# Layer with gated linear attention, pooling, memory attention and routed experts

A Trainium2 kernel in raw Bass, and a series of changes to it. Each change is traced through the code, then its result is given.

The kernel takes 320 tokens, in tiles of 128, 128 and 64, through gated linear attention, pooling, memory attention and a mixture of 32 experts with four choices per token. Each engine runs its own instruction stream, and semaphores alone order them over one SBUF arena and the eight PSUM banks of `ps`. Before the experts, `Jobs` gives each PSUM result a number: its bank is that number modulo 8, readers wait on the count `filled`, and the PE waits on `freed` before it refills a bank. In the expert part the PE gathers up to 64 tokens per expert, forms the up and down products and scatters them back with `combine`, while ACT empties banks and the DVE adds into `acc`. A loop under `overflowing` runs further blocks of 64 slots when an expert has more tokens than the first block holds.

## The inputs

The reference program's inputs, by name, type and shape:

~~~text
x_prompt: float32 [1, 256, 1024]
x_sample: float32 [1, 64, 1024]
mem_prompt: float32 [1, 256, 1024]
state_gla: float32 [1, 1, 4, 64, 128]
state_pool: float32 [1, 1, 15, 512]
cache_mem_k: float32 [1, 1, 256, 4, 256]
cache_mem_v: float32 [1, 1, 256, 4, 256]
norm_mix: float32 [1, 1024]
w_in: float32 [1, 1024, 2064]
w_gate: float32 [1, 16, 256]
b_gate: float32 [1, 256]
gla_gain: float32 [1, 512]
pool_w: float32 [1, 4, 128, 128]
pool_scale: float32 [1, 512]
w_out: float32 [1, 1024, 1024]
norm_mem_q: float32 [1, 1024]
norm_mem_kv: float32 [1, 1024]
w_mq: float32 [1, 1024, 1024]
w_mk: float32 [1, 1024, 1024]
w_mv: float32 [1, 1024, 1024]
w_mo: float32 [1, 1024, 1024]
norm_moe: float32 [1, 1024]
w_router: float32 [1, 1024, 32]
b_router: float32 [1, 32]
w_up: float32 [1, 32, 1024, 2048]
b_up: float32 [1, 32, 2048]
w_down: float32 [1, 32, 1024, 1024]
b_down: float32 [1, 32, 1024]
norm_final: float32 [1024]
~~~

## The kernel

This version passes the check below. Parts that the changes do not touch are left out, as marked.

~~~python
from contextlib import ExitStack, contextmanager
import concourse.bass as bass
from concourse import mybir
F32 = mybir.dt.float32
I32 = mybir.dt.int32
ALU = mybir.AluOpType
ACT = mybir.ActivationFunctionType
AX = mybir.AxisListType
P = 128
D = 1024
KT = D // P
LP, LS = 256, 64
NT = LP + LS
TILES = [(0, 128), (128, 128), (256, 64)]
HEADS, DK, DV = 4, 64, 128
KW, GW = HEADS * DK, HEADS * DV
RANK = 16
CHUNK = 64
NCH = NT // CHUNK
POOL = 512
BUF = 15
UP_P, UP_S = BUF + LP, BUF + LS
UPAD = UP_P + UP_S
NMEM, AH, AHD = 256, 4, 256
E = 32
DFF = 1024
SLOTS = 64
NBLK = NT // SLOTS
EPS = 1e-6
COL = dict(q=0, k=KW, v=2 * KW, g=2 * KW + GW, r=2 * KW + 2 * GW, u=2 * KW + 2 * GW + RANK)
class Jobs:
    def __init__(self, table):
        self.job, self.order, count = {}, [], {"A": 0, "D": 0}
        for n, (name, last) in enumerate(table):
            count[last] += 1
            self.job[name] = (n, last, count[last])
            self.order.append((last, count[last]))
    def bank(self, name):
        return self.job[name][0] % 8
    def filled_at(self, name):
        return self.job[name][0] + 1
    def freed_at(self, name):
        return self.job[name][1:]
    def occupant_before(self, name):
        n = self.job[name][0]
        return self.order[n - 8] if n >= 8 else None
# ... lines 47 to 77 left out
def build(nc, a, o):
    J = Jobs(job_table())
    with ExitStack() as ctx:
        sems = {}
        def S(name):
            if name not in sems:
                sems[name] = ctx.enter_context(nc.semaphore(name))
            return sems[name]
        ps = ctx.enter_context(nc.psum_tensor("ps", [P, 8, 512], F32))
        nwords = 40960 + 12248
        arena = ctx.enter_context(nc.sbuf_tensor("arena", [P, nwords], F32))
        def reg(at, n):
            assert at + n <= nwords
            return arena[:, at:at + n]
# ... lines 92 to 96 left out
        def take(n):
            nonlocal c
            r = reg(c, n); c += n
            return r
# ... lines 101 to 163 left out
        def takeA(n):
            nonlocal at
            r = reg(at, n); at += n
            return r
# ... lines 168 to 174 left out
        AT = takeA(1536).rearrange("p (i h t) -> p i h t", i=3, h=4)
# ... lines 176 to 202 left out
        Y = reg(x_at + 1024, 512)
        U = reg(XT_at, 1024)
        lin = reg(XT_at + 1024, 512).rearrange("p (k s) -> p k s", k=KT)
        XG = reg(XT_at + 1536, 512)
        XTe = reg(XT_at + 2048, 512).rearrange("p (q h s) -> p q h s", q=4, h=2)
        OH = reg(OH_at, 384).rearrange("p (i s) -> p i s", i=3)
        GT = reg(GT_at, NT)
# ... lines 210 to 225 left out
        def took(eng, name):
            eng.wait_ge(filled, J.filled_at(name))
        def has(eng, name):
            last, n = J.freed_at(name)
            eng.wait_ge(freed[last], n)
        def bank(name, n=512, rows=P):
            return ps[0:rows, J.bank(name), 0:n]
        PAIRS = E // 2
        def up_src(e):
            src = a["w_up"][0]
            src = src[bass.ds(e, 1)] if not isinstance(e, int) else src[e:e + 1]
            return src.rearrange("a (k p) f -> p (a k) f", p=P)
        def down_src(e):
            src = a["w_down"][0]
            src = src[bass.ds(e, 1)] if not isinstance(e, int) else src[e:e + 1]
            return src.rearrange("a (k p) f -> p (a k) f", p=P)
        def over_experts(eng, one):
            one(0, 0, 0, True, False)
            one(1, 1, 0, False, False)
            with eng.Fori(1, PAIRS - 1) as i:
                for h in range(2):
                    one(i * 2 + h, h, i, False, False)
            one(E - 2, 0, PAIRS - 1, False, False)
            one(E - 1, 1, PAIRS - 1, False, True)
        @contextmanager
        def overflowing(eng):
            eng.wait_ge(S("overflow"), 1)
            with eng.If(eng.value_load(over_i[0:1, 0:1], min_val=0, max_val=1) > 0):
                yield
        def moe_sync(sp):
            def one(e, h, pair, first, last):
                if isinstance(e, int) and e + 2 >= E:
                    return
                sp.wait_ge(S("up_done"), e + 1)
                for c_ in range(4):
                    sp.dma_start((upA, upB)[h][:, 2 * c_:2 * c_ + 2, :], up_src(e + 2)[:, 2 * c_:2 * c_ + 2, :]
                                 ).then_inc(S(f"up{'AB'[h]}_in{c_}"), 16)
            over_experts(sp, one)
            sp.wait_ge(S("up_done"), E - 1)
            sp.wait_ge(S("down_done"), E)
            with overflowing(sp):
                with sp.Fori(0, E) as e:
                    sp.wait_ge(S("up_done"), E + e * (NBLK - 1))
                    for c_ in range(4):
                        sp.dma_start(upA[:, 2 * c_:2 * c_ + 2, :], up_src(e)[:, 2 * c_:2 * c_ + 2, :]
                                     ).then_inc(S(f"upA_in{c_}"), 16)
                    sp.wait_ge(S("down_done"), E + e * (NBLK - 1))
                    for c_ in range(2):
                        sp.dma_start(wdn[:, 4 * c_:4 * c_ + 4, :], down_src(e)[:, 4 * c_:4 * c_ + 4, :]
                                     ).then_inc(S(f"down_in{c_}"), 16)
                sp.wait_ge(S("up_done"), E * NBLK)
            sp.dma_start(nfinal, a["norm_final"].rearrange("(a d) -> a d", a=1).broadcast_to([P, D])).then_inc(S("nf_in"), 16)
            for i, (t0, n) in enumerate(TILES):
                sp.wait_ge(S("y"), i + 1)
                dst = o["y_p"][0, t0:t0 + n, :] if i < 2 else o["y_s"][0]
                sp.dma_start(dst, acc[0:n, i, :]).then_inc(S("y_out"), 16)
            sp.wait_ge(S("y_out"), 48)
            sp.wait_ge(S("k_out"), 16)
            sp.wait_ge(S("v_out"), 16)
            sp.wait_ge(S("states_out"), 32)
            sp.wait_ge(S("hist_out"), 32)
        def gather(pe, at_bank):
            for i in range(3):
                for hd in range(2):
                    ins = pe.matmul(ps[64 * hd:64 * hd + 64, at_bank, :], OH[:, i, 0:SLOTS],
                                    Hm[:, i, 512 * hd:512 * hd + 512], start=(i == 0), stop=(i == 2))
            return ins
        def gather_turn(pe, at_bank):
            for q in range(4):
                ins = pe.transpose(ps[:, at_bank, 128 * q:128 * q + 128], XG[:, 128 * q:128 * q + 128], ident[:, :])
            return ins
        def slots_turn(pe, at_bank, e):
            for i, (t0, n) in enumerate(TILES):
                pe.transpose(ps[:, at_bank, t0:t0 + n], OH[0:n, i, :], ident[0:n, 0:n])
            for i in range(3):
                g = Gm[:, i, e:e + 1] if isinstance(e, int) else Gm[:, i, bass.ds(e, 1)]
                ins = pe.matmul(ps[:, at_bank, NT:NT + 1], OH[:, i, :], g, start=(i == 0), stop=(i == 2))
            return ins
        def up_product(pe, w, k0, nk):
            for k in range(k0, k0 + nk):
                for n_ in range(2):
                    for half in range(2):
                        ins = pe.matmul(ps[64 * half:64 * half + 64, n_, :], XTe[:, k % 4, k // 4, :],
                                        w[:, k, 1024 * half + 512 * n_:1024 * half + 512 * n_ + 512],
                                        start=(k == 0), stop=(k == KT - 1))
            return ins
        def up_turn(pe, f0, nf):
            for f in range(f0, f0 + nf):
                ins = pe.transpose(ps[:, 2 + f // 4, 128 * (f % 4):128 * (f % 4) + 128], U[:, 128 * f:128 * f + 128],
                                   ident[:, :])
            return ins
        def down_product(pe, k0, nk):
            for k in range(k0, k0 + nk):
                for n_ in range(2):
                    ins = pe.matmul(ps[64 * n_:64 * n_ + 64, 6, :], lin[:, k, :],
                                    wdn[:, k, 512 * n_:512 * n_ + 512], start=(k == 0), stop=(k == KT - 1))
            return ins
        def combine(pe, i, at_bank=4):
            t0, n = TILES[i]
            for n_ in range(2):
                ins = pe.matmul(ps[0:n, at_bank + n_, :], GT[64 * n_:64 * n_ + 64, t0:t0 + n], Y[64 * n_:64 * n_ + 64, :],
                                start=True, stop=True)
            return ins
        def down_bias(pe, i):
            t0, n = TILES[i]
            for n_ in range(2):
                ins = pe.matmul(ps[0:n, 4 + n_, :], GtT[:, t0:t0 + n], bdrow[:, 512 * n_:512 * n_ + 512],
                                start=True, stop=True)
            return ins
        def moe_tensor(pe):
            has(pe, "GT"), has(pe, "rank")
            pe.wait_ge(S("slots"), 1)
            pe.wait_ge(S("Hm"), 3)
            pe.wait_ge(S("moe_zero"), 2)
            gather(pe, 6).then_inc(S("gathered"), 1)
            pe.wait_ge(S("gather_read"), 1)
            gather_turn(pe, 7).then_inc(S("gather_turned"), 1)
            def one(e, h, pair, first, last):
                pe.wait_ge(S("tokens_in"), e + 1)
                slots_turn(pe, 7, e).then_inc(S("slots_turned"), 1)
                if not first:
                    pe.wait_ge(S("up_read"), e)
                for c_ in range(4):
                    pe.wait_ge(S(f"up{'AB'[h]}_in{c_}"), (pair + 1) * 16)
                    ins = up_product(pe, (upA, upB)[h], 2 * c_, 2)
                ins.then_inc(S("up_done"), 1)
                if first:
                    pe.wait_ge(S("bdown_in"), 16)
                else:
                    pe.wait_ge(S("y_read"), e)
                    pe.wait_ge(S("combined"), e * 3)
                (down_bias if first else combine)(pe, 0).then_inc(S("combine"), 1)
                if not last:
                    pe.wait_ge(S("slots"), e + 2)
                    gather(pe, 6).then_inc(S("gathered"), 1)
                pe.wait_ge(S("combined"), e * 3 + 1)
                (down_bias if first else combine)(pe, 1).then_inc(S("combine"), 1)
                pe.wait_ge(S("up_read"), e + 1)
                if not first:
                    pe.wait_ge(S("act"), e)
                up_turn(pe, 0, 4)
                pe.wait_ge(S("combined"), e * 3 + 2)
                up_turn(pe, 4, 4).then_inc(S("up_turned"), 1)
                (down_bias if first else combine)(pe, 2).then_inc(S("combine"), 1)
                if not last:
                    pe.wait_ge(S("gather_read"), e + 2)
                    pe.wait_ge(S("slots_read"), e + 1)
                    gather_turn(pe, 7).then_inc(S("gather_turned"), 1)
                pe.wait_ge(S("act"), e + 1)
                for c_ in range(2):
                    pe.wait_ge(S(f"down_in{c_}"), (e + 1) * 16)
                    ins = down_product(pe, 4 * c_, 4)
                ins.then_inc(S("down_done"), 1)
            over_experts(pe, one)
            for i in range(3):
                if i == 0:
                    pe.wait_ge(S("y_read"), E)
                    pe.wait_ge(S("slots_read"), E)
                pe.wait_ge(S("combined"), E * 3 + i)
                combine(pe, i).then_inc(S("combine"), 1)
            pe.wait_ge(S("combined"), E * 3 + 3)
            with overflowing(pe), pe.Fori(0, E) as e:
                for b in range(1, NBLK):
                    n = E + e * (NBLK - 1) + (b - 1)
                    pe.wait_ge(S("slots"), n + 1)
                    slots_turn(pe, 7, e).then_inc(S("slots_turned"), 1)
                    gather(pe, 6).then_inc(S("gathered"), 1)
                    pe.wait_ge(S("slots_read"), n + 1)
                    pe.wait_ge(S("gather_read"), n + 1)
                    gather_turn(pe, 7).then_inc(S("gather_turned"), 1)
                    pe.wait_ge(S("tokens_in"), n + 1)
                    for c_ in range(4):
                        if b == 1:
                            pe.wait_ge(S(f"upA_in{c_}"), (PAIRS + 1 + e) * 16)
                        ins = up_product(pe, upA, 2 * c_, 2)
                    ins.then_inc(S("up_done"), 1)
                    pe.wait_ge(S("up_read"), n + 1)
                    up_turn(pe, 0, KT).then_inc(S("up_turned"), 1)
                    pe.wait_ge(S("act"), n + 1)
                    for c_ in range(2):
                        if b == 1:
                            pe.wait_ge(S(f"down_in{c_}"), (E + 1 + e) * 16)
                        ins = down_product(pe, 4 * c_, 4)
                    ins.then_inc(S("down_done"), 1)
                    pe.wait_ge(S("y_read"), n + 1)
                    for i in range(3):
                        combine(pe, i, 4 - 2 * i).then_inc(S("combine"), 1)
        def moe_act(act):
            act.wait_ge(S("gathered"), 1)
            act.activation(XG[:, :], ps[:, 6, :], ACT.Copy).then_inc(S("gather_read"), 1)
            def one(e, h, pair, first, last):
                act.wait_ge(S("up_done"), e + 1)
                act.activation(U[:, :], ps[:, 0:2, :].rearrange("p b f -> p (b f)"), ACT.Copy).then_inc(S("up_read"), 1)
                if not last:
                    act.wait_ge(S("gathered"), e + 2)
                    act.activation(XG[:, :], ps[:, 6, :], ACT.Copy).then_inc(S("gather_read"), 1)
                act.wait_ge(S("combine"), e * 3 + 3)
                act.wait_ge(S("slots_turned"), e + 1)
                act.activation(gate_col, ps[:, 7, NT:NT + 1], ACT.Copy).then_inc(S("gate_col"), 1)
                act.activation(GT[:, :], ps[:, 7, 0:NT], ACT.Copy).then_inc(S("slots_read"), 1)
                act.wait_ge(S("glu"), e * 2 + 2)
                act.activation(sg, glu, ACT.Sigmoid, scale=1.702).then_inc(S("sigmoid"), 1)
                act.wait_ge(S("gate_col"), e + 1)
                act.wait_ge(S("down_done"), e + 1)
                act.activation(Y[:, :], ps[:, 6, :], ACT.Copy, scale=gate_col).then_inc(S("y_read"), 1)
                if not last:
                    for c_ in range(2):
                        act.dma_start(wdn[:, 4 * c_:4 * c_ + 4, :], down_src(e + 1)[:, 4 * c_:4 * c_ + 4, :]
                                      ).then_inc(S(f"down_in{c_}"), 16)
            over_experts(act, one)
            with overflowing(act), act.Fori(0, E) as e:
                for b in range(1, NBLK):
                    n = E + e * (NBLK - 1) + (b - 1)
                    act.wait_ge(S("slots_turned"), n + 1)
                    act.activation(gate_col, ps[:, 7, NT:NT + 1], ACT.Copy).then_inc(S("gate_col"), 1)
                    act.activation(GT[:, :], ps[:, 7, 0:NT], ACT.Copy).then_inc(S("slots_read"), 1)
                    act.wait_ge(S("gathered"), n + 1)
                    act.activation(XG[:, :], ps[:, 6, :], ACT.Copy).then_inc(S("gather_read"), 1)
                    act.wait_ge(S("up_done"), n + 1)
                    act.activation(U[:, :], ps[:, 0:2, :].rearrange("p b f -> p (b f)"), ACT.Copy).then_inc(S("up_read"), 1)
                    act.wait_ge(S("glu"), n * 2 + 2)
                    act.activation(sg, glu, ACT.Sigmoid, scale=1.702).then_inc(S("sigmoid"), 1)
                    act.wait_ge(S("gate_col"), n + 1)
                    act.wait_ge(S("down_done"), n + 1)
                    act.activation(Y[:, :], ps[:, 6, :], ACT.Copy, scale=gate_col).then_inc(S("y_read"), 1)
            for i, (t0, n) in enumerate(TILES):
                act.wait_ge(S("acc_done"), 1)
                act.activation(wide2[0:n, :], acc[0:n, i, :], ACT.Square, accum_out=ss2[0:n, 3 + i:4 + i]).then_inc(S("ssq3"), 1)
                act.wait_ge(S("meansq3"), i + 1)
                act.activation(rs2[0:n, i:i + 1], rs2[0:n, i:i + 1], ACT.Sqrt).then_inc(S("root3"), 1)
        def moe_dve(dve):
            def slots(e, block=0):
                for i in range(3):
                    r = rankx[:, i, e:e + 1] if isinstance(e, int) else rankx[:, i, bass.ds(e, 1)]
                    ins = dve.tensor_scalar(OH[:, i, :], iota[:, :], float(SLOTS * block), r, ALU.add, ALU.is_equal)
                return ins
            def swiglu(e, n, down_done):
                u = ps[:, 2:4, :].rearrange("p b (k s) -> p (b k) s", s=P)
                be = bupT[:, e, :] if isinstance(e, int) else bupT[:, bass.ds(e, 1), :].rearrange("p e f -> p (e f)")
                dve.tensor_tensor(glu, u[:, :, 0:SLOTS], be[:, 0:8].unsqueeze(2).broadcast_to([P, KT, SLOTS]),
                                  ALU.add).then_inc(S("glu"), 1)
                if down_done is not None:
                    dve.wait_ge(S("down_done"), down_done)
                dve.tensor_tensor(lin, u[:, :, SLOTS:P], be[:, 8:16].unsqueeze(2).broadcast_to([P, KT, SLOTS]),
                                  ALU.add).then_inc(S("lin"), 1)
                dve.wait_ge(S("glu"), n * 2 + 1)
                dve.tensor_scalar(glu, glu, 7.0, None, ALU.min).then_inc(S("glu"), 1)
                dve.wait_ge(S("lin"), n * 3 + 1)
                dve.tensor_scalar(lin, lin, 7.0, -7.0, ALU.min, ALU.max).then_inc(S("lin"), 1)
                dve.wait_ge(S("glu"), n * 2 + 2)
                dve.wait_ge(S("lin"), n * 3 + 2)
                dve.scalar_tensor_tensor(lin, lin, 1.0, glu, ALU.add, ALU.mult).then_inc(S("lin"), 1)
                dve.wait_ge(S("lin"), n * 3 + 3)
                dve.wait_ge(S("sigmoid"), n + 1)
                dve.tensor_tensor(lin, lin, sg, ALU.mult).then_inc(S("act"), 1)
            def tokens():
                g = g_moe.rearrange("p (h q) -> p q h", h=2).unsqueeze(3).broadcast_to([P, 4, 2, SLOTS])
                return dve.tensor_tensor(XTe, ps[:, 7, :].rearrange("p (q h s) -> p q h s", q=4, h=2), g, ALU.mult)
            dve.wait_ge(S("rankx"), 3)
            slots(0).then_inc(S("slots"), 1)
            dve.tensor_reduce(nover, rankx.rearrange("p i e -> p (i e)"), AX.X, ALU.max).then_inc(S("rank_max"), 1)
            dve.wait_ge(S("gather_turned"), 1)
            tokens().then_inc(S("tokens_in"), 1)
            def one(e, h, pair, first, last):
                dve.wait_ge(S("slots_turned"), e + 1)
                if not last:
                    slots(e + 1).then_inc(S("slots"), 1)
                def combined(i):
                    dve.wait_ge(S("combine"), e * 3 + i + 1)
                    n = TILES[i][1]
                    dve.tensor_tensor(acc[0:n, i, :], ps[0:n, 4:6, :].rearrange("p b f -> p (b f)"), acc[0:n, i, :],
                                      ALU.add).then_inc(S("combined"), 1)
                combined(0)
                combined(1)
                dve.wait_ge(S("up_turned"), e + 1)
                swiglu(e, e, None if first else e)
                combined(2)
                if not last:
                    dve.wait_ge(S("gather_turned"), e + 2)
                    dve.wait_ge(S("up_done"), e + 1)
                    tokens().then_inc(S("tokens_in"), 1)
            over_experts(dve, one)
            dve.wait_ge(S("nover"), 1)
            dve.tensor_scalar(over_i, small[:, 131:132], float(SLOTS) - 0.5, None, ALU.is_gt).then_inc(S("overflow"), 1)
            for i, (t0, n) in enumerate(TILES):
                dve.wait_ge(S("combine"), E * 3 + i + 1)
                dve.tensor_tensor(acc[0:n, i, :], ps[0:n, 4:6, :].rearrange("p b f -> p (b f)"), acc[0:n, i, :],
                                  ALU.add).then_inc(S("combined"), 1)
            with overflowing(dve), dve.Fori(0, E) as e:
                for b in range(1, NBLK):
                    n = E + e * (NBLK - 1) + (b - 1)
                    slots(e, b).then_inc(S("slots"), 1)
                    dve.wait_ge(S("gather_turned"), n + 1)
                    tokens().then_inc(S("tokens_in"), 1)
                    dve.wait_ge(S("up_turned"), n + 1)
                    swiglu(e, n, None)
                    for i, (t0, rows) in enumerate(TILES):
                        dve.wait_ge(S("combine"), n * 3 + i + 1)
                        dve.tensor_tensor(acc[0:rows, i, :], ps[0:rows, 4 - 2 * i:6 - 2 * i, :].rearrange("p b f -> p (b f)"),
                                          acc[0:rows, i, :], ALU.add).then_inc(S("combined"), 1)
                dve.wait_ge(S("combined"), n * 3 + 3)
            dve.tensor_copy(all_in[:, :], nover[:, :]).then_inc(S("acc_done"), 1)
            for i, (t0, n) in enumerate(TILES):
                dve.wait_ge(S("ssq3"), i + 1)
                dve.tensor_scalar(rs2[0:n, i:i + 1], ss2[0:n, 3 + i:4 + i], 1.0 / D, EPS, ALU.mult, ALU.add).then_inc(S("meansq3"), 1)
                dve.wait_ge(S("root3"), i + 1)
                dve.reciprocal(rs2[0:n, i:i + 1], rs2[0:n, i:i + 1]).then_inc(S("rstd3"), 1)
                dve.wait_ge(S("rstd3"), i + 1)
                dve.wait_ge(S("nf_in"), 16)
# ... lines 535 to 538 left out
        def _(sp):
            def load(dst, src, name):
                sp.dma_start(dst, src).then_inc(S(name), 16)
            win = a["w_in"][0].rearrange("(k p) f -> p k f", p=P)
            def wcols(w, c0, n):
                return w[0].rearrange("(k p) f -> p k f", p=P)[:, :, c0:c0 + n]
            def wrows(w, k0, n):
                return w[0].rearrange("(k p) f -> p k f", p=P)[:, k0:k0 + n, :]
            load(mem[:, :, :], a["mem_prompt"][0].rearrange("(i p) d -> p i d", p=P), "mem_in")
            for i in range(4):
                load(wmk[:, 2 * i:2 * i + 2, :], wrows(a["w_mk"], 2 * i, 2), f"wmk_in{i}")
            load(xtok[:, 0:2, :], a["x_prompt"][0].rearrange("(i p) d -> p i d", p=P), "x_in")
            load(xtok[0:LS, 2, :], a["x_sample"][0], "xs_in")
            for i in range(4):
                load(wmv[:, 2 * i:2 * i + 2, :], wrows(a["w_mv"], 2 * i, 2), f"wmv_in{i}")
            load(w_qk, win[:, :, 0:2 * KW], "wqk_in")
            load(w_v, win[:, :, COL["v"]:COL["v"] + GW], "wv_in")
            load(w_u, win[:, :, COL["u"]:COL["u"] + POOL], "wu_in")
            load(w_g, win[:, :, COL["g"]:COL["g"] + GW], "wg_in")
            has(sp, "K3")
            load(Ks[:, :, :], a["cache_mem_k"][0, 0].rearrange("(i p) h d -> p i (h d)", p=P), "ks_in")
            has(sp, "V3")
            load(Vs[:, :, :], a["cache_mem_v"][0, 0].rearrange("(i p) h d -> p i (h d)", p=P), "vs_in")
            for i in range(4):
                load(wsq[:, i], wcols(a["w_out"], 256 * i, 256), f"wout_in{i}")
            has(sp, "g3")
            load(poolw, a["pool_w"][0].rearrange("g c d -> c g d"), "poolw_in")
            has(sp, "oT3")
            sp.wait_ge(S("hist_out"), 32)
            for i in range(4):
                load(upA[:, 2 * i:2 * i + 2, :], a["w_up"][0, 0].rearrange("(k p) f -> p k f", p=P)[:, 2 * i:2 * i + 2, :], f"upA_in{i}")
            for i in range(4):
                has(sp, f"out{2 * i + 1}")
                load(wsq[:, i], wcols(a["w_mq"], 256 * i, 256), f"wmq_in{i}")
            for i in range(4):
                has(sp, f"mq{2 * i + 1}")
                load(wsq[:, i], wcols(a["w_mo"], 256 * i, 256), f"wmo_in{i}")
            has(sp, "PV4")
            sp.wait_ge(S("v_out"), 16)
            sp.wait_ge(S("states_out"), 32)
            for i in range(4):
                load(upB[:, 2 * i:2 * i + 2, :], a["w_up"][0, 1].rearrange("(k p) f -> p k f", p=P)[:, 2 * i:2 * i + 2, :], f"upB_in{i}")
            has(sp, "mo7")
            for i in range(2):
                load(wdn[:, 4 * i:4 * i + 4, :], a["w_down"][0, 0].rearrange("(k p) f -> p k f", p=P)[:, 4 * i:4 * i + 4, :], f"down_in{i}")
            moe_sync(sp)
        @block.gpsimd
        def _(pool):
# ... lines 587 to 589 left out
            pool.memset(below[:, :], 1.0).then_inc(S("const0"), 1)
            pool.memset(small[:, :], 0.0).then_inc(S("const0"), 1)
            pool.memset(smallrows[:, :], 0.0).then_inc(S("const0"), 1)
            pool.wait_ge(S("const0"), 6)
# ... lines 594 to 596 left out
            for name, n in (("norm_mix", 8), ("norm_mem_q", 8), ("norm_mem_kv", 8), ("norm_moe", 8),
                            ("gla_gain", 4), ("pool_scale", 4)):
                pool.dma_start(smallrows[r:r + n, :], a[name][0].rearrange("(k p) -> k p", p=P)).then_inc(S("vec_in"), 16)
                r += n
            pool.dma_start(buprow[0:E, :], a["b_up"][0]).then_inc(S("bup_in"), 16)
            pool.dma_start(wr_col, a["w_in"][0].rearrange("(k p) f -> p k f", p=P)[:, :, COL["r"]:COL["r"] + RANK]).then_inc(S("wr_in"), 16)
            pool.dma_start(wgate[0:RANK, :], a["w_gate"][0]).then_inc(S("wgate_in"), 16)
# ... lines 604 to 608 left out
            pool.affine_select(out=below[:, :], in_=below[:, :], compare_op=ALU.is_gt, fill=0.0, base=0,
                               pattern=[[1, P]], channel_multiplier=-1).then_inc(S("const2"), 1)
            pool.iota(iota[:, :].bitcast(I32), [[0, 2], [1, SLOTS]], 0, 0).then_inc(S("const2"), 1)
            pool.memset(rT[0:32, :], 1.0).then_inc(S("rT_ones"), 1)
            pool.memset(upad[:, :, 0:BUF], 0.0).then_inc(S("upad_zero"), 1)
# ... lines 614 to 637 left out
            for j in range(4):
# ... lines 639 to 642 left out
                pool.tensor_tensor(dst[:, j:4, off:UPAD], src[:, j:4, off:UPAD], src[:, j:4, 0:UPAD - off],
                                   ALU.add).then_inc(S("window"), 1)
                steps += 1
                if j == 0:
# ... lines 647 to 673 left out
            pool.wait_ge(S("k_out"), 16)
            pool.memset(Hm[64:P, 2, :], 0.0).then_inc(S("moe_zero"), 1)
            pool.wait_ge(S("moe_zero"), 1)
            pool.memset(gpad[:, :, :], 0.0).then_inc(S("moe_zero"), 1)
            pool.dma_start(bdrow, a["b_down"][0]).then_inc(S("bdown_in"), 16)
# ... lines 679 to 682 left out
            def copy(dst, src, name=None, scale=1.0):
                i = act.activation(dst, src, ACT.Copy, scale=scale)
                return i
            def free(ins, name):
                assert J.freed_at(name) == ("A", free.n + 1), name
                free.n += 1
                ins.then_inc(freed["A"], 1)
# ... lines 690 to 714 left out
            def gained(k):
                has(act, f"xT{k}")
                if k == 0:
                    has(act, "bup")
                act.activation(gxT[:, k, :], xT[:, k, :], ACT.Copy, scale=g_mix[:, k:k + 1]).then_inc(S("gx"), 1)
# ... lines 720 to 828 left out
        def _(dve):
            def free(ins, name):
                assert J.freed_at(name) == ("D", free.n + 1), (name, free.n)
                free.n += 1
                ins.then_inc(freed["D"], 1)
# ... lines 834 to 934 left out
            dve.wait_ge(S("g_exp"), 1)
            dve.tensor_scalar(sgT_e, sgT_e, 1.0, None, ALU.add).then_inc(S("silu"), 1)
            dve.wait_ge(S("silu"), 1)
            dve.reciprocal(sgT_e, sgT_e).then_inc(S("silu"), 1)
            dve.wait_ge(S("silu"), 2)
            dve.tensor_tensor(sgT_f, sgT_f, sgT_e, ALU.mult).then_inc(S("silu"), 1)
# ... lines 941 to 947 left out
            for i, (t0, n) in enumerate(TILES):
                dve.wait_ge(S("o_sq"), i + 1)
                dve.tensor_reduce(sso[0:n, i, :], osq[0:n, i, :].rearrange("p (h e) -> p h e", h=4), AX.X,
                                  ALU.add).then_inc(S("o_sum"), 1)
            dve.wait_ge(S("o_sum"), 3)
            dve.tensor_scalar(small[:, 22:34], small[:, 10:22], 1.0 / DV, EPS, ALU.mult, ALU.add).then_inc(S("meansq_o"), 1)
            dve.wait_ge(S("root_o"), 1)
            dve.reciprocal(small[:, 22:34], small[:, 22:34]).then_inc(S("rstd_o"), 1)
            dve.wait_ge(S("rstd_o"), 1)
            for i, (t0, n) in enumerate(TILES):
# ... lines 958 to 968 left out
            def queries(k):
                took(dve, f"mq{k}")
                free(dve.tensor_tensor(aqT[:, k, :], bank(f"mq{k}", NT), rstdb[:, :], ALU.mult), f"mq{k}")
            took(dve, "rms1")
            free(dve.tensor_scalar(rstdb[:, :], bank("rms1", NT), 1.0 / D, EPS, ALU.mult, ALU.add), "rms1")
            dve.wait_ge(S("root1"), 1)
            dve.reciprocal(rstdb[:, :], rstdb[:, :]).then_inc(S("rstd1"), 1)
            dve.wait_ge(S("rstd1"), 1)
            for k in range(KT):
# ... lines 978 to 988 left out
            for j in range(6):
                has(dve, f"s{j}")
                n = P if j < 4 else 64
                c0 = (j // 2) * 4 + 2 * (j % 2)
                dve.reciprocal(rinv[0:n, c0:c0 + 2], rs[0:n, c0:c0 + 2]).then_inc(S("rinv"), 1)
                dve.wait_ge(S("rinv"), j + 1)
                for h2 in range(2):
                    h = 2 * (j % 2) + h2
                    v_ = probs_p[:, j // 2, h, :] if j < 4 else probs_s[0:64, h, :]
                    dve.tensor_scalar(v_, v_, rinv[0:n, c0 + h2:c0 + h2 + 1], None, ALU.mult).then_inc(S("probs"), 1)
            for h in range(4):
                took(dve, f"PT{h}")
# ... lines 1001 to 1008 left out
            dve.wait_ge(S("ssq2"), 3)
            dve.tensor_scalar(rs2[:, :], ss2[:, 0:3], 1.0 / D, EPS, ALU.mult, ALU.add).then_inc(S("meansq2"), 1)
            dve.wait_ge(S("root2"), 1)
            dve.reciprocal(rs2[:, :], rs2[:, :]).then_inc(S("rstd2"), 1)
            dve.wait_ge(S("rstd2"), 1)
            took(dve, "router")
            for i, (t0, n) in enumerate(TILES):
                ins = dve.scalar_tensor_tensor(logit[0:n, i, :], ps[0:n, J.bank("router"), 32 * i:32 * i + 32],
                                               rs2[0:n, i:i + 1], brout[0:n, :], ALU.mult, ALU.add)
            free(ins, "router")
            has(dve, "router")
            dve.wait_ge(S("moe_zero"), 2)
            for i, (t0, n) in enumerate(TILES):
                dve.max(top8[0:n, i, :], logit[0:n, i, :]).then_inc(S("max8"), 1)
            dve.memset(rankx[64:P, 2, :], -1.0)
            dve.memset(Gm[64:P, 2, :], 0.0)
            dve.memset(sel[64:P, 2, :], 0.0).then_inc(S("max8"), 1)
            dve.wait_ge(S("max8"), 4)
            dve.tensor_scalar(nt1[:, :], top8[:, :, 0], -1.0, None, ALU.mult).then_inc(S("top"), 1)
            for i, (t0, n) in enumerate(TILES):
                dve.max_index(topi[0:n, i, :], top8[0:n, i, :], logit[0:n, i, :]).then_inc(S("top_at"), 1)
# ... lines 1030 to 1033 left out
            for k in range(4):
                for i, (t0, n) in enumerate(TILES):
                    if k == 0:
                        ins = dve.tensor_scalar(sel[0:n, i, :], iota[0:n, 0:E], topf[0:n, i, 0:1], None, ALU.is_equal)
                    else:
                        ins = dve.scalar_tensor_tensor(sel[0:n, i, :], iota[0:n, 0:E], topf[0:n, i, k:k + 1],
                                                       sel[0:n, i, :], ALU.is_equal, ALU.add)
                    ins.then_inc(S("sel"), 1)
                dve.wait_ge(S("sel"), 3 * k + 3)
            dve.wait_ge(S("sel"), 12)
            dve.wait_ge(S("gate_e"), 3)
            for i, (t0, n) in enumerate(TILES):
                dve.tensor_tensor(gpad[0:n, i, 64:96], gpad[0:n, i, 64:96], sel[0:n, i, :], ALU.mult).then_inc(S("gsel"), 1)
            dve.wait_ge(S("gsel"), 3)
            dve.tensor_reduce(gsum[:, :], gpad[:, :, 64:96], AX.X, ALU.add).then_inc(S("gsel"), 1)
            dve.wait_ge(S("gsel"), 4)
            dve.reciprocal(gsum[:, 0:2], gsum[:, 0:2]).then_inc(S("gsel"), 1)
            dve.reciprocal(gsum[0:64, 2:3], gsum[0:64, 2:3]).then_inc(S("gsel"), 1)
            dve.wait_ge(S("gsel"), 6)
            for i, (t0, n) in enumerate(TILES):
                dve.tensor_scalar(gpad[0:n, i, 64:96], gpad[0:n, i, 64:96], gsum[0:n, i:i + 1], None,
                                  ALU.mult).then_inc(S("gates"), 1)
            dve.wait_ge(S("gates"), 3)
            for i, (t0, n) in enumerate(TILES):
                dve.tensor_copy(Gm[0:n, i, :], gpad[0:n, i, 64:96]).then_inc(S("Gm"), 1)
            took(dve, "rank")
            for i, (t0, n) in enumerate(TILES):
                ins = dve.scalar_tensor_tensor(rankx[0:n, i, :], ps[0:n, J.bank("rank"), 32 * i:32 * i + 32], 1.0,
                                               sel[0:n, i, :], ALU.add, ALU.mult)
            free(ins, "rank")
            has(dve, "rank")
            for i, (t0, n) in enumerate(TILES):
                dve.tensor_scalar(rankx[0:n, i, :], rankx[0:n, i, :], -1.0, None, ALU.add).then_inc(S("rankx"), 1)
            for i, (t0, n) in enumerate(TILES):
                dve.tensor_scalar(Hm[0:n, i, :], acc[0:n, i, :], rs2[0:n, i:i + 1], None, ALU.mult).then_inc(S("Hm"), 1)
            moe_dve(dve)
        @block.tensor
        def _(pe):
            def begin(name):
                before = J.occupant_before(name)
                if before:
                    pe.wait_ge(freed[before[0]], before[1])
            def end(ins):
                ins.then_inc(filled, 1)
            def turn(name, pieces):
                begin(name)
                for c0, src, rows, cols in pieces:
                    ins = pe.transpose(ps[0:cols, J.bank(name), c0:c0 + rows], src, ident[0:rows, 0:rows])
                end(ins)
            def project(name, w, x, rows=P):
                begin(name)
                for k in range(KT):
                    ins = pe.matmul(bank(name, NT, rows), w[:, k, :], x[:, k, :], start=(k == 0), stop=(k == KT - 1))
                end(ins)
            pe.wait_ge(S("const1"), 1)
            pe.wait_ge(S("vec_in"), 96)
            turn("vec", [(0, smallrows[0:40, :], 40, P)])
            pe.wait_ge(S("bup_in"), 16)
            turn("bup", [(E * f, buprow[0:E, 128 * f:128 * f + 128], E, P) for f in range(16)])
            pe.wait_ge(S("mem_in"), 16)
            for j in range(4):
                turn(f"memT{j}", [(256 * kk + 128 * i, mem[:, i, 128 * (2 * j + kk):128 * (2 * j + kk) + 128], P, P)
                                  for kk in range(2) for i in range(2)])
            def memory_product(what, w, sem):
                for j in range(4):
                    begin(f"{what}{j}")
                for k in range(KT):
                    if k % 2 == 0:
                        pe.wait_ge(S(f"{sem}{k // 2}"), 16)
                        if what == "K":
                            has(pe, f"memT{k // 2}")
                    for j in range(4):
                        ins = pe.matmul(bank(f"{what}{j}"), memT[:, k, 128 * (j // 2):128 * (j // 2) + 128],
                                        w[:, k, 512 * (j % 2):512 * (j % 2) + 512], start=(k == 0), stop=(k == KT - 1))
                        if k == KT - 1:
                            end(ins)
            memory_product("K", wmk, "wmk_in")
            pe.wait_ge(S("x_in"), 16)
            pe.wait_ge(S("xs_in"), 16)
            for k in range(KT):
                turn(f"xT{k}", [(t0, xtok[0:n, i, 128 * k:128 * k + 128], n, P) for i, (t0, n) in enumerate(TILES)])
            pe.wait_ge(S("diag"), 3)
            begin("rms0")
            for i, (t0, n) in enumerate(TILES):
# ... lines 1118 to 1142 left out
            for i, (t0, n) in enumerate(TILES):
                begin(f"v{i}")
                for k in range(KT):
                    ins = pe.matmul(bank(f"v{i}", 512, n), gxT[:, k, t0:t0 + n], w_v[:, k, :], start=(k == 0),
                                    stop=(k == KT - 1))
                end(ins)
            pe.wait_ge(S("log_a"), 2)
            pe.wait_ge(S("const2"), 4)
            for j in range(2):
                begin(f"cum{j}")
                for i, (t0, n) in enumerate(TILES):
                    ins = pe.matmul(bank(f"cum{j}", NT)[:, t0:t0 + n], la0[0:n, i, 128 * j:128 * j + 128], tri[0:n, 0:n],
                                    start=True, stop=True)
                end(ins)
            pe.wait_ge(S("prev_in"), 16)
            turn("prevT", [(BUF * g, prevrow[0:BUF, 128 * g:128 * g + 128], BUF, P) for g in range(4)])
            pe.wait_ge(S("wu_in"), 16)
            for g in range(4):
                project(f"u{g}", w_u[:, :, 128 * g:128 * g + 128], gxT)
            pe.wait_ge(S("kl"), 1)
            for j, tiles in enumerate(((0, 1), (2,))):
                begin(f"klT{j}")
                for m, i in enumerate(tiles):
                    t0, n = TILES[i]
                    for r_ in range(2):
# ... lines 1168 to 1172 left out
            for i, (t0, n) in enumerate(TILES):
# ... lines 1174 to 1177 left out
                end(ins)
            pe.wait_ge(S("wg_in"), 16)
            for g in range(4):
                project(f"g{g}", w_g[:, :, 128 * g:128 * g + 128], gxT)
# ... lines 1182 to 1310 left out
IN = ["x_prompt", "x_sample", "mem_prompt", "state_gla", "state_pool", "cache_mem_k", "cache_mem_v", "norm_mix",
      "w_in", "w_gate", "b_gate", "gla_gain", "pool_w", "pool_scale", "w_out", "norm_mem_q", "norm_mem_kv", "w_mq",
      "w_mk", "w_mv", "w_mo", "norm_moe", "w_router", "b_router", "w_up", "b_up", "w_down", "b_down", "norm_final"]
OUT = [("y_p", (1, LP, D)), ("y_s", (1, LS, D)), ("gla_p", (1, 1, HEADS, DK, DV)), ("pool_p", (1, 1, BUF, POOL)),
       ("mem_k", (1, 1, NMEM, AH, AHD)), ("mem_v", (1, 1, NMEM, AH, AHD)), ("gla_s", (1, 1, HEADS, DK, DV)),
       ("pool_s", (1, 1, BUF, POOL))]
def kernel(**inputs):
# ... lines 1318 to 1322 left out
    for name in IN:
        x = np.ascontiguousarray(inputs[name])
        arrays[f"in_{name}"] = x
        a[name] = nc.dram_tensor(f"in_{name}", x.shape, mybir.dt.from_np(x.dtype), kind="ExternalInput").ap()
    for name, shape in OUT:
        o[name] = nc.dram_tensor(f"out_{name}", shape, F32, kind="ExternalOutput").ap()
# ... lines 1329 to 1332 left out
~~~

## The check

Each version is built for the chip and then run in the instruction-level simulator with its race detector on. The run must end, and the outputs must be finite and agree with the reference within bounds. A version can fail by a data race (a PSUM bank conflict among them), a semaphore race, a deadlock, NaN or inf, wrong values, a read of memory that it has not written, or a refusal by the build. The simulator fills memory that was never written with NaN and refuses most reads of bytes that still belong to an earlier tile.

## Change 1, to the kernel above

~~~diff
--- before.py
+++ after.py
@@ -394,6 +394,7 @@
                     pe.wait_ge(S("gather_read"), n + 1)
                     gather_turn(pe, 7).then_inc(S("gather_turned"), 1)
                     pe.wait_ge(S("tokens_in"), n + 1)
+                    pe.wait_ge(S("combined"), n * 3 + 3)
                     for c_ in range(4):
                         if b == 1:
                             pe.wait_ge(S(f"upA_in{c_}"), (PAIRS + 1 + e) * 16)
@@ -520,10 +521,11 @@
                     dve.wait_ge(S("up_turned"), n + 1)
                     swiglu(e, n, None)
                     for i, (t0, rows) in enumerate(TILES):
-                        dve.wait_ge(S("combine"), n * 3 + i + 1)
+                        dve.wait_ge(S("combine"), n * 3 + 3 + i + 1)
                         dve.tensor_tensor(acc[0:rows, i, :], ps[0:rows, 4 - 2 * i:6 - 2 * i, :].rearrange("p b f -> p (b f)"),
                                           acc[0:rows, i, :], ALU.add).then_inc(S("combined"), 1)
-                dve.wait_ge(S("combined"), n * 3 + 3)
+                    dve.wait_ge(S("combined"), n * 3 + 6)
+            dve.wait_ge(S("combined"), E * 3 + 3)
             dve.tensor_copy(all_in[:, :], nover[:, :]).then_inc(S("acc_done"), 1)
             for i, (t0, n) in enumerate(TILES):
                 dve.wait_ge(S("ssq3"), i + 1)
~~~

In the overflow loop, the PE waits on `combined` before `up_product`, and the DVE raises its `combine` thresholds by three and waits on `combined` in every block. Two things are to be checked: whether `combine` reaches `n * 3 + 3 + i + 1` only once tile `i` of that block is written, and whether `combined` at `n * 3 + 3` is always reached before the block's `up_product`.

Before the overflow loop, `one` increments `combine` three times for each of 32 experts, and the closing `for i in range(3):` adds three: 99. In the first block `n` is 32, so the DVE waits for 100, 101 and 102. Each `combine(pe, i, 4 - 2 * i).then_inc(S("combine"), 1)` puts its increment on that tile's second matmul, and the Trainium skill's TensorE page has matmuls complete in program order. Every block adds three while `n` rises by one, so each threshold arrives exactly when tile `i` lies in its banks.

`combined` counts the DVE's adds and also stands at 96 + 3 = 99 before the loop, which is `n * 3 + 3` for `n` = 32. Each block's three adds raise it to `n * 3 + 6`, the PE's threshold in the next block. The PE therefore waits only for adds of an earlier stage, and no circle forms.

On either path `dve.wait_ge(S("combined"), E * 3 + 3)` asks for 99, which the closing adds have supplied.

Verdict: it passes the check.

Result: the version passed the check.

## Change 2, on top of change 1

~~~diff
--- before.py
+++ after.py
@@ -394,7 +394,6 @@
                     pe.wait_ge(S("gather_read"), n + 1)
                     gather_turn(pe, 7).then_inc(S("gather_turned"), 1)
                     pe.wait_ge(S("tokens_in"), n + 1)
-                    pe.wait_ge(S("combined"), n * 3 + 3)
                     for c_ in range(4):
                         if b == 1:
                             pe.wait_ge(S(f"upA_in{c_}"), (PAIRS + 1 + e) * 16)
~~~

The PE's wait on `combined` ahead of `up_product` in the overflow loop is removed. Two things are to be checked: whether `tokens_in` at `n + 1` implies that the DVE has finished reading banks 0 and 1 for the preceding block's last tile, and whether the first overflow block's `up_product` is ordered after the adds that precede the loop.

The add of tile 2 reads `4 - 2 * i:6 - 2 * i`, banks 0 and 1, and `up_product` writes those banks as `n_`. In the version it starts from, the DVE closes every block with `dve.wait_ge(S("combined"), n * 3 + 6)`. It issues the next block's `tokens().then_inc(S("tokens_in"), 1)` only behind that wait. `tokens_in` stands at 1 + 31 = 32 before the loop and gains one per block. For block 33 the PE needs 34, which needs the DVE past `combined` at 102, so all three adds of block 32 have finished. The adds on banks 2 to 5 are covered too, and ACT's copy to `U` by `pe.wait_ge(S("up_read"), n + 1)` in the block before.

The first block has `n` = 32 and no block before it. The PE runs `pe.wait_ge(S("combined"), E * 3 + 3)` ahead of `with overflowing(pe), pe.Fori(0, E) as e:`, and 99 counts every add before the loop. Those adds read `4:6` only. `up_product` therefore stays ordered behind every reader of its banks.

Verdict: it passes the check.

Result: the version passed the check.

## Change 3, on top of change 2

~~~diff
--- before.py
+++ after.py
@@ -441,15 +441,16 @@
                     act.activation(GT[:, :], ps[:, 7, 0:NT], ACT.Copy).then_inc(S("slots_read"), 1)
                     act.wait_ge(S("gathered"), n + 1)
                     act.activation(XG[:, :], ps[:, 6, :], ACT.Copy).then_inc(S("gather_read"), 1)
-                    act.wait_ge(S("up_done"), n + 1)
+                    act.wait_ge(S("up_done"), (n + 1) * 4)
                     act.activation(U[:, :], ps[:, 0:2, :].rearrange("p b f -> p (b f)"), ACT.Copy).then_inc(S("up_read"), 1)
                     act.wait_ge(S("glu"), n * 2 + 2)
                     act.activation(sg, glu, ACT.Sigmoid, scale=1.702).then_inc(S("sigmoid"), 1)
                     act.wait_ge(S("gate_col"), n + 1)
-                    act.wait_ge(S("down_done"), n + 1)
+                    act.wait_ge(S("down_done"), (n + 1) * 2)
                     act.activation(Y[:, :], ps[:, 6, :], ACT.Copy, scale=gate_col).then_inc(S("y_read"), 1)
-            for i, (t0, n) in enumerate(TILES):
-                act.wait_ge(S("acc_done"), 1)
+                    act.wait_ge(S("combined"), n * 3 + 6)
+            for i, (t0, n) in enumerate(TILES):
+                act.wait_ge(S("combined"), E * 3 + i + 1)
                 act.activation(wide2[0:n, :], acc[0:n, i, :], ACT.Square, accum_out=ss2[0:n, 3 + i:4 + i]).then_inc(S("ssq3"), 1)
                 act.wait_ge(S("meansq3"), i + 1)
                 act.activation(rs2[0:n, i:i + 1], rs2[0:n, i:i + 1], ACT.Sqrt).then_inc(S("root3"), 1)
@@ -465,7 +466,7 @@
                 dve.tensor_tensor(glu, u[:, :, 0:SLOTS], be[:, 0:8].unsqueeze(2).broadcast_to([P, KT, SLOTS]),
                                   ALU.add).then_inc(S("glu"), 1)
                 if down_done is not None:
-                    dve.wait_ge(S("down_done"), down_done)
+                    dve.wait_ge(S("down_done"), down_done * 2)
                 dve.tensor_tensor(lin, u[:, :, SLOTS:P], be[:, 8:16].unsqueeze(2).broadcast_to([P, KT, SLOTS]),
                                   ALU.add).then_inc(S("lin"), 1)
                 dve.wait_ge(S("glu"), n * 2 + 1)
@@ -486,6 +487,23 @@
             dve.tensor_reduce(nover, rankx.rearrange("p i e -> p (i e)"), AX.X, ALU.max).then_inc(S("rank_max"), 1)
             dve.wait_ge(S("gather_turned"), 1)
             tokens().then_inc(S("tokens_in"), 1)
+            dve.wait_ge(S("gate_e"), 3)
+            for i, (t0, n) in enumerate(TILES):
+                dve.tensor_tensor(gpad[0:n, i, 64:96], gpad[0:n, i, 64:96], sel[0:n, i, :], ALU.mult).then_inc(S("gsel"), 1)
+            dve.wait_ge(S("gsel"), 3)
+            dve.tensor_reduce(gsum[:, :], gpad[:, :, 64:96], AX.X, ALU.add).then_inc(S("gsel"), 1)
+            dve.wait_ge(S("gsel"), 4)
+            dve.reciprocal(gsum[:, 0:2], gsum[:, 0:2]).then_inc(S("gsel"), 1)
+            dve.reciprocal(gsum[0:64, 2:3], gsum[0:64, 2:3]).then_inc(S("gsel"), 1)
+            dve.wait_ge(S("gsel"), 6)
+            for i, (t0, n) in enumerate(TILES):
+                dve.tensor_scalar(gpad[0:n, i, 64:96], gpad[0:n, i, 64:96], gsum[0:n, i:i + 1], None,
+                                  ALU.mult).then_inc(S("gates"), 1)
+            dve.wait_ge(S("gates"), 3)
+            for i, (t0, n) in enumerate(TILES):
+                dve.tensor_copy(Gm[0:n, i, :], gpad[0:n, i, 64:96]).then_inc(S("Gm"), 1)
+            dve.wait_ge(S("nover"), 1)
+            dve.tensor_scalar(over_i, small[:, 131:132], float(SLOTS) - 0.5, None, ALU.is_gt).then_inc(S("overflow"), 1)
             def one(e, h, pair, first, last):
                 dve.wait_ge(S("slots_turned"), e + 1)
                 if not last:
@@ -502,14 +520,12 @@
                 combined(2)
                 if not last:
                     dve.wait_ge(S("gather_turned"), e + 2)
-                    dve.wait_ge(S("up_done"), e + 1)
+                    dve.wait_ge(S("up_done"), (e + 1) * 4)
                     tokens().then_inc(S("tokens_in"), 1)
             over_experts(dve, one)
-            dve.wait_ge(S("nover"), 1)
-            dve.tensor_scalar(over_i, small[:, 131:132], float(SLOTS) - 0.5, None, ALU.is_gt).then_inc(S("overflow"), 1)
             for i, (t0, n) in enumerate(TILES):
                 dve.wait_ge(S("combine"), E * 3 + i + 1)
-                dve.tensor_tensor(acc[0:n, i, :], ps[0:n, 4:6, :].rearrange("p b f -> p (b f)"), acc[0:n, i, :],
+                dve.tensor_tensor(acc[0:n, i, :], ps[0:n, 4 - 2 * i:6 - 2 * i, :].rearrange("p b f -> p (b f)"), acc[0:n, i, :],
                                   ALU.add).then_inc(S("combined"), 1)
             with overflowing(dve), dve.Fori(0, E) as e:
                 for b in range(1, NBLK):
@@ -524,8 +540,6 @@
                         dve.tensor_tensor(acc[0:rows, i, :], ps[0:rows, 4 - 2 * i:6 - 2 * i, :].rearrange("p b f -> p (b f)"),
                                           acc[0:rows, i, :], ALU.add).then_inc(S("combined"), 1)
                     dve.wait_ge(S("combined"), n * 3 + 6)
-            dve.wait_ge(S("combined"), E * 3 + 3)
-            dve.tensor_copy(all_in[:, :], nover[:, :]).then_inc(S("acc_done"), 1)
             for i, (t0, n) in enumerate(TILES):
                 dve.wait_ge(S("ssq3"), i + 1)
                 dve.tensor_scalar(rs2[0:n, i:i + 1], ss2[0:n, 3 + i:4 + i], 1.0 / D, EPS, ALU.mult, ALU.add).then_inc(S("meansq3"), 1)
@@ -546,6 +560,7 @@
             def wrows(w, k0, n):
                 return w[0].rearrange("(k p) f -> p k f", p=P)[:, k0:k0 + n, :]
             load(mem[:, :, :], a["mem_prompt"][0].rearrange("(i p) d -> p i d", p=P), "mem_in")
+            sp.wait_ge(S("vec_in"), 96)
             for i in range(4):
                 load(wmk[:, 2 * i:2 * i + 2, :], wrows(a["w_mk"], 2 * i, 2), f"wmk_in{i}")
             load(xtok[:, 0:2, :], a["x_prompt"][0].rearrange("(i p) d -> p i d", p=P), "x_in")
~~~

Thresholds on `up_done` and `down_done` are multiplied, `acc_done` gives way to `combined`, the final adds read other banks, a gate chain and the `overflow` test are placed early in `moe_dve`, and SP waits on `vec_in`. Two things are to be checked: whether the PE's increments reach the new `up_done` and `down_done` thresholds, and whether the added chain's `gsel` and `gates` waits order its own steps.

The PE calls `ins.then_inc(S("up_done"), 1)` after its `c_` loop, once per expert in `one`. At `e` = 0 the DVE now asks for `(e + 1) * 4` = 4 before the `tokens()` that would raise `tokens_in` to 2. The PE needs that 2 to start expert 1, so `up_done` stays at 1. `down_done * 2` is out of reach likewise. The DVE meets these waits inside `one`, behind the whole added chain.

The same chain already runs before `moe_dve(dve)`, and the diff leaves it there. That run raises `gsel` by 3 + 1 + 2 = 6 and `gates` by 3, and the DVE waits for both totals. In the added copy, `dve.wait_ge(S("gsel"), 3)` finds at least 6 and holds nothing. The `tensor_reduce` over `gpad[:, :, 64:96]` follows three multiplies that write those columns, with nothing ordering it after them. The Trainium skill's VectorE page says the drain between instructions does not make a same-engine read after write safe. This read of `gpad` races with its writers before any unreachable threshold is met.

Verdict: it fails with a data race.

Result: the version failed with a data race.

~~~text
RaceCondition: Single-core race (core 0)
READ(arena) without proper synchronization with prior op WRITE(arena) which is DVE instruction #212, but this READ is only synchronized with DVE instructions through #209.
Prior Instruction I-1242 : DVE TensorTensor wait:S[gate_e]>=3 out=[dt.float32@arena_set+51808:[[53208, 128], [1, 32]]] in=[dt.float32@arena_set+51808:[[53208, 128], [1, 32]], dt.float32@arena_set+51648:[[53208, 128], [1, 32]]] op=AluOpType.mult  update:S[gsel]++1
Current Instruction I-1246 : DVE TensorReduce wait:S[gsel]>=3 out=[dt.float32@arena_set+42782:[[53208, 128], [1, 3]]] in=[dt.float32@arena_set+51808:[[53208, 128], [96, 3], [1, 32]]] op=AluOpType.add axis=AxisListType.X  update:S[gsel]++1
~~~
